# A change to a kernel

A Trainium2 kernel in raw Bass. Each change is traced through the code before it is run; then its result is given, and at the end why.

## The inputs

From the reference program:

~~~python
D_MODEL = 1024
BATCH = 1
SEQ = 256
DEPTH = 2
DEC_BATCH = 8
DEC_SEQ = 1
PAST_LEN = 2048
PAGE_SIZE = 128
D_A = D_MODEL // 2
D_B = D_MODEL // 2
CONV_A = 3
CONV_B = 31
D_IN = 3 * D_A + 2 * D_B
POOL_WINDOWS = (2, 4, 8, 16)
N_POOL = len(POOL_WINDOWS)
POOL_GROUP = D_MODEL // N_POOL
POOL_CTX = max(POOL_WINDOWS) - 1
D_FF = 2816
N_EXPERTS = 8
TOP_K = 2
D_FF_EXPERT = 3584
MOE_BLOCK = 128
N_EVEN = (DEPTH + 1) // 2
N_ODD = DEPTH // 2
EPS = 1e-6
kernel_name = "hybrid_conv_pool_moe_adaln_step"
_drawn_inputs = setup_inputs
def setup_inputs(seed: int = 0) -> dict:
    key = jax.random.key(seed)
    ks = jax.random.split(key, 32)
    f32 = jnp.float32
    nrm = lambda k, s, sc: jax.random.normal(k, s, f32) * sc
    D = D_MODEL
    return {
        "x_prompt": nrm(ks[0], (BATCH, SEQ, D), 1.0),
        "x_sample": nrm(ks[1], (DEC_BATCH, DEC_SEQ, D), 1.0),
        "state_a": nrm(ks[2], (N_EVEN, DEC_BATCH, CONV_A - 1, D_A), 1.0),
        "state_b": nrm(ks[3], (N_EVEN, DEC_BATCH, CONV_B - 1, D_B), 0.5),
        "state_c": nrm(ks[4], (N_ODD, DEC_BATCH, POOL_CTX, D), 1.0),
        "c_prompt": nrm(ks[5], (BATCH, D), 1.0),
        "c_sample": nrm(ks[6], (DEC_BATCH, D), 1.0),
        "w_ada": nrm(ks[7], (DEPTH, D, 6 * D), 0.5 * D ** -0.5),
        "b_ada": nrm(ks[8], (DEPTH, 6 * D), 0.02),
        "norm_mix": 1.0 + nrm(ks[9], (DEPTH, D), 0.02),
        "norm_ffn": 1.0 + nrm(ks[10], (DEPTH, D), 0.02),
        "norm_out": 1.0 + nrm(ks[11], (D,), 0.02),
        "w_in": nrm(ks[12], (N_EVEN, D, D_IN), D ** -0.5),
        "w_conv_a": nrm(ks[13], (N_EVEN, CONV_A, D_A), CONV_A ** -0.5),
        "w_conv_b": nrm(ks[14], (N_EVEN, CONV_B, D_B), CONV_B ** -0.5),
        "b_conv_b": nrm(ks[15], (N_EVEN, D_B), 0.02),
        "ln_b_g": 1.0 + nrm(ks[16], (N_EVEN, D_B), 0.02),
        "ln_b_b": nrm(ks[17], (N_EVEN, D_B), 0.02),
        "w_out": nrm(ks[18], (N_EVEN, D_A + D_B, D), (D_A + D_B) ** -0.5),
        "w_ffn_gate": nrm(ks[19], (N_EVEN, D, D_FF), D ** -0.5),
        "w_ffn_up": nrm(ks[20], (N_EVEN, D, D_FF), D ** -0.5),
        "w_ffn_down": nrm(ks[21], (N_EVEN, D_FF, D), D_FF ** -0.5),
        "w_pool": nrm(ks[22], (N_ODD, N_POOL, POOL_GROUP, POOL_GROUP), POOL_GROUP ** -0.5),
        "pool_scale": 1.0 + nrm(ks[23], (N_ODD, D), 0.1),
        "w_router": nrm(ks[24], (N_ODD, D, N_EXPERTS), D ** -0.5),
        "b_router": nrm(ks[25], (N_ODD, N_EXPERTS), 0.01),
        "w_exp_gate": nrm(ks[26], (N_ODD, N_EXPERTS, D, D_FF_EXPERT), D ** -0.5),
        "w_exp_up": nrm(ks[27], (N_ODD, N_EXPERTS, D, D_FF_EXPERT), D ** -0.5),
        "w_exp_down": nrm(ks[28], (N_ODD, N_EXPERTS, D_FF_EXPERT, D), D_FF_EXPERT ** -0.5),
    }
def setup_inputs(seed=0):
    import zlib
    import numpy as np
    out = dict(_drawn_inputs(seed))
    spreads = {}
    factors = {'norm_out': 22.027,
     'b_conv_b': 8.0,
     'ln_b_g': 24.739,
     'ln_b_b': 27.187,
     'norm_ffn': 5.357,
     'pool_scale': 9.843,
     'b_router': 8.0}
    for name, (base, spread) in spreads.items():
        noise = np.random.default_rng([zlib.crc32(name.encode()), seed]).standard_normal(out[name].shape)
        drawn = base * np.exp(spread * noise) if base else spread * noise
        out[name] = __import__('jax').numpy.asarray(drawn.astype(out[name].dtype))
    for name, factor in factors.items():
        out[name] = (out[name] * factor).astype(out[name].dtype)
    return out
~~~

## The kernel

This version passes the check below. Parts that the changes do not touch are left out, as marked.

~~~python
from contextlib import ExitStack
import concourse.bass as bass
from concourse import mybir
F32 = mybir.dt.float32
I32 = mybir.dt.int32
ALU = mybir.AluOpType
ACT = mybir.ActivationFunctionType
ENG = mybir.EngineType
AX_X = mybir.AxisListType.X
P = 128
D = 1024
DT = D // P
NP = 256
NS = 8
NT = NP + NS
# ... lines 16 to 18 left out
KA, KB = 3, 31
WINDOWS = (2, 4, 8, 16)
CTX = max(WINDOWS) - 1
DFF = 2816
FT = DFF // P
NE = 8
# ... lines 25 to 37 left out
ROLES = ("large", "small")
# ... lines 39 to 42 left out
PAIRS = NE // 2
# ... lines 44 to 46 left out
GMAX = BOTH // GRP
DQ = D // QUAD
# ... lines 49 to 75 left out
        elif i in (2, 4):
# ... lines 77 to 90 left out
    for kind, s, order in PHASES:
# ... lines 92 to 101 left out
LOADS, PAIR_SPAN = pair_loads()
# ... lines 103 to 109 left out
def weight_stream(w_ada, w_in, w_out, w_gate, w_up, w_down, w_pool):
    units = []
    def block(w, c0, cols=BLK):
        rows = w.shape[0] // P
# ... lines 114 to 116 left out
    for step in schedule():
        if step[0] == "ada":
            _, layer, sb, k = step
            units.append((w_ada[layer][k * P:(k + 1) * P, sb * SUPER:(sb + 1) * SUPER]
                          .rearrange("p (k n) -> p k n", k=4), 4, BLK))
        elif step[0] in ("in", "down"):
# ... lines 123 to 125 left out
        elif step[0] in ("gate", "up"):
# ... lines 127 to 140 left out
def bank_uses():
# ... lines 142 to 147 left out
    for step in schedule():
# ... lines 149 to 158 left out
        elif step[0] == "ada":
            if step[3] == 0:
                u.append((f"acc{step[1]}_{step[2]}", 7))
        elif step[0] == "turn":
            u.append((f"turn{step[1]}_{step[2]}", 6))
        elif step[0] == "in":
            tiles(f"in{step[1]}_{t}" for t in range(4))
# ... lines 166 to 174 left out
        elif step[0] in ("gate", "up"):
            tiles(f"{step[0]}{t}" for t in ffn_tiles(step[1]))
        elif step[0] in ("ln_sum", "ln_ssq"):
            u.append((step[0], 2 if step[0] == "ln_sum" else 1))
        elif step[0] == "new_ab":
            tiles(["new_a_prompt", "new_a_sample", "new_b_prompt", "new_b_sample"])
# ... lines 181 to 188 stand in the diff
        seen[b] += 1
        plan[label] = (b, seen[b])
    return plan, seen
def build(nc, x_prompt, x_sample, state_a, state_b, state_c, c_prompt, c_sample, w_ada, b_ada, norm_mix,
          norm_ffn, norm_out, w_in, w_conv_a, w_conv_b, b_conv_b, ln_b_g, ln_b_b, w_out, w_ffn_gate,
          w_ffn_up, w_ffn_down, w_pool, pool_scale, w_router, b_router, w_exp_gate, w_exp_up, w_exp_down,
          y_prompt, y_sample, new_a_prompt, new_a_sample, new_b_prompt, new_b_sample, new_c_prompt,
          new_c_sample):
# ... lines 197 to 199 left out
    plan, bank_total = bank_uses()
    with ExitStack() as ctx:
        def sb(name, shape, dt=F32):
            return ctx.enter_context(nc.sbuf_tensor(name, shape, dt))
        def sem(name):
            return ctx.enter_context(nc.semaphore(name))
        bank = [ctx.enter_context(nc.psum_tensor(f"bank{b}", [P, 512], F32)) for b in range(8)]
        filled = [sem(f"bank{b}_filled") for b in range(8)]
        emptied = [sem(f"bank{b}_emptied") for b in range(8)]
# ... lines 209 to 212 left out
        ROWS = sb("ROWS", [P, 3072])
        HT = sb("HT", [P, DT * NT])
        BIG = sb("BIG", [P, FT * NT])
        MIX = sb("MIX", [P, 4224])
# ... lines 217 to 235 left out
        sq = cut(ROWS, 0, DT, NT)
# ... lines 237 to 257 left out
        out_rows = cut(MIX, 0, GMAX, DQ)
# ... lines 259 to 261 left out
        COND = sb("COND", [P, 2444])
# ... lines 263 to 266 left out
        ones = cut(COND, 1092, P)
        before = cut(COND, 1220, P)
# ... lines 269 to 283 left out
        order = cut(BIG, 4224, NE, NE)
        moved = cut(BIG, 4224 + 64, 6, NE, NE)
        pm_sorted = cut(BIG, 4224 + 64 + 384, 3, 2 * NE)
        y_rows = h_rows
        ident = sb("ident", [P, P])
# ... lines 289 to 326 left out
        pm = sb("pm", [P, 3, 2 * NE])
# ... lines 328 to 330 left out
        flag = sb("flag", [P, 2 * NE + 1], I32)
        pm_rows = nc.dram_tensor("pm_rows", [2 * NE, NT], F32).ap()
        s = {}
        def on(name):
            if name not in s:
                s[name] = sem(name)
            return s[name]
# ... lines 338 to 347 left out
        def window(eng, i, d0, d1):
            w, dst, src = WINDOWS[i], bufs[i % 2], bufs[(i + 1) % 2]
            if i == 0:
                eng.tensor_copy(dst[:, d0:d1, 16:17], hT[:, d0:d1, 0:1])
                return eng.tensor_tensor(dst[:, d0:d1, 17:], hT[:, d0:d1, 1:NP], hT[:, d0:d1, 0:NP - 1], ALU.add)
            back = 16 - w // 2
            return eng.tensor_tensor(dst[:, d0:d1, 16:], src[:, d0:d1, 16:], src[:, d0:d1, back:back + NP], ALU.add)
        def head(i):
            w, here = WINDOWS[i], slice(2 * i, 2 * i + 2)
            first = bufs[i % 2][:, here, 16:16 + w - 1]
            return nc.vector.scalar_tensor_tensor(first, first, float(w), share[:, 0:w - 1].unsqueeze(1).to_broadcast([P, 2, w - 1]),
                                          ALU.mult, ALU.mult)
        def difference(i):
# ... lines 361 to 369 stand in the diff
            eng.br(loop)
# ... lines 371 to 377 stand in the diff
            with nc.body(f"{tag}_not_thin", valid_engines=[kind]):
                eng.br_lt(form, SLIM, on_true=f"{tag}_narrow", on_false=f"{tag}_mid")
            for name, groups in VARIANTS:
                with nc.body(f"{tag}_{name}", valid_engines=[kind]):
                    if name != "narrow":
                        turn_back = eng.mark_branch_hint_location()
                    body(ps * PAIRS + j, j, groups)
                    nc.regs_alu(step, step, 1, op=ALU.add)
                    done = end if name == "mid" else f"{tag}_{name}_done"
                    eng.br_lt(step, PAIRS, on_true=loop, on_false=done).branch_hint(turn_back)
                if name != "mid":
                    with nc.body(done, valid_engines=[kind]):
                        eng.br(end)
# ... lines 391 to 393 left out
        def _(sp):
# ... lines 395 to 443 left out
            def first_pair_loads():
# ... lines 445 to 448 left out
                small = expert_at(1)
# ... lines 450 to 461 left out
            with sp.If(passes == 2):
                with sp.Fori(0, PAIRS) as i:
                    pair_units(expert_at(i * 2), expert_at(i * 2 + 1), (i + PAIRS) * PAIR_LOADS)
                sp.wait_ge(on("small_out_done"), 2 * PAIRS)
            sp.wait_ge(on("small_out_done"), PAIRS)
            sp.dma_start(out_gain, norm_out.unsqueeze(0).to_broadcast([P, D])).then_inc(on("out_gain_loaded"), 16)
# ... lines 468 to 474 left out
        def _(pool):
            g = nc.gpsimd
            chain = [0]
            def link(ins):
                chain[0] += 1
                ins.then_inc(on("pool_chain"), 1)
                pool.wait_ge(on("pool_chain"), chain[0])
# ... lines 482 to 496 left out
            for i, w in enumerate(WINDOWS):
# ... lines 498 to 502 left out
            g.affine_select(out=ident[:], in_=ident[:], compare_op=ALU.not_equal, fill=1.0, base=0,
# ... lines 504 to 519 left out
            g.memset(up_b[:, :, 0:KB - 1], 0.0).then_inc(on("pads_ready"), 1)
            def sample_mod(n):
                pool.wait_ge(on("gain_ready"), n + 1)
                if n:
                    pool.wait_ge(on("x_ready"), n * DT)
# ... lines 525 to 534 stand in the diff
                link(g.tensor_tensor(hs, hs, rstd[:, NP:NT].unsqueeze(1).to_broadcast([P, DT, NS]), ALU.mult))
                g.tensor_tensor(hs, hs, shift_of(n)[:, :, 1:NC], ALU.add).then_inc(on("hs_ready"), 1)
            def add_squares(n):
                for d in range(1, DT):
                    pool.wait_ge(on("sq_ready"), n * DT + d + 1)
                    ins = g.tensor_tensor(sq[:, 0, :], sq[:, 0, :], sq[:, d, :], ALU.add)
                    if d < DT - 1:
                        link(ins)
                ins.then_inc(on("squares_added"), 1)
            def pool_samples():
                pool.wait_ge(on("hs_ready"), 3)
# ... lines 546 to 565 stand in the diff
            g.iota(slot_row[:, 0:WIDE].bitcast(I32), [[-1, WIDE]], base=WIDE, channel_multiplier=0).then_inc(on("slots_i"), 1)
            g.iota(slot_row[:, WIDE:BOTH].bitcast(I32), [[1, SMALL]], base=1, channel_multiplier=0).then_inc(on("slots_i"), 1)
            pool.wait_ge(on("slots_i"), 2)
            g.tensor_copy(slot_row, slot_row.bitcast(I32)).then_inc(on("slots_ready"), 1)
        @block.scalar
        def _(act):
            a = nc.scalar
            chain = [0]
            def link(ins):
                chain[0] += 1
                ins.then_inc(on("act_chain"), 1)
                act.wait_ge(on("act_chain"), chain[0])
            def wait_bank(label):
                b, n = plan[label]
                act.wait_ge(filled[b], n)
                return bank[b]
            def empty(label, ins):
                ins.then_inc(emptied[plan[label][0]], 1)
            def landed(label):
                act.wait_ge(emptied[plan[label][0]], plan[label][1])
# ... lines 586 to 589 left out
            act.dma_start(b_rt[:], b_router.to_broadcast([P, NE])).then_inc(on("router_loaded"), 16)
# ... lines 591 to 594 left out
            def squares(n):
                a.preload_act_table_set("natural_log_exp_and_others")
                if n == 0:
                    act.wait_ge(on("x0_ready"), 1)
                    a.activation(sq.rearrange("p t n -> p (t n)"), xT[:].rearrange("p t n -> p (t n)"), ACT.Square,
                                 scale=ROOT_MEAN).then_inc(on("sq_ready"), DT)
                    return
                for d in range(DT):
                    act.wait_ge(on("x_ready"), (n - 1) * DT + d + 1)
                    a.activation(sq[:, d, :], xT[:, d, :], ACT.Square, scale=ROOT_MEAN).then_inc(on("sq_ready"), 1)
            def root_mean(n):
                label = f"ssq{n}"
                empty(label, a.activation(rstd[:], wait_bank(label)[:, 0:NT], ACT.Ln, bias=eps[:]))
                landed(label)
                a.activation(rstd[:], rstd[:], ACT.Exp, scale=-0.5).then_inc(on("rstd_ready"), 1)
            def shifts(n):
                for d in range(DT):
                    act.wait_ge(on("scaled"), n * DT + d + 1)
                    a.activation(hT[:, d, 0:NP], hT[:, d, 0:NP], ACT.Identity,
                                 bias=shift_of(n)[:, d, 0:1]).then_inc(on("h_ready"), 1)
# ... lines 615 to 630 left out
            def ada_copy(layer, sb):
                if layer or sb:
                    before_it = f"turn{layer}_{sb - 1}" if sb else f"turn{layer - 1}_{SUPERS - 1}"
                    act.wait_ge(filled[plan[before_it][0]], plan[before_it][1])
# ... lines 635 to 640 left out
            act.dma_start(new_c_sample[0, :, 0:CTX - 1, :], state_c[0, :, 1:CTX, :]).then_inc(on("stored"), 16)
# ... lines 642 to 674 left out
            root_mean(1)
            shifts(1)
            def store_new_ab():
                for i, (label, rows, dst) in enumerate((
                        ("new_a_prompt", KA - 1, new_a_prompt[0, 0]), ("new_a_sample", NS, new_a_sample[0, :, KA - 2, :]),
                        ("new_b_prompt", KB - 1, new_b_prompt[0, 0]), ("new_b_sample", NS, new_b_sample[0, :, KB - 2, :]))):
                    b, n = plan[label]
                    empty(label, a.activation(new_rows[0:rows, i, :], wait_bank(label)[0:rows, :], ACT.Copy))
                    act.wait_ge(emptied[b], n)
                    act.dma_start(dst, new_rows[0:rows, i, :]).then_inc(on("new_stored"), 16)
                act.dma_start(state_c_rows[0:NS * CTX, :], state_c[0].rearrange("b k d -> (b k) d")).then_inc(on("state_c_loaded"), 16)
# ... lines 686 to 697 left out
                empty(f"state_c{j}", a.activation(dst, src, ACT.Copy))
            act.wait_ge(on("new_stored"), 4 * 16)
            squares(2)
            root_mean(2)
# ... lines 702 to 712 stand in the diff
                    label = f"rows{t}{h}"
                    empty(label, a.activation(h_rows[0:n, t, h * 512:(h + 1) * 512], wait_bank(label)[0:n, :], ACT.Copy))
            rows(0)
            rows(1)
# ... lines 717 to 719 left out
            rows(2)
            def take_batch(p, groups):
                here = slice(columns_of("large", groups[0] - 1), columns_of("small", groups[1]))
                for b in GATHER_BANKS:
                    act.wait_ge(on("gathered"), p * 4 + (b + 1))
                    src = bank[b][:, 0:2 * BOTH].rearrange("p (t n) -> p t n", t=2)[:, :, here]
                    a.activation(xg[:, 2 * b:2 * b + 2, here], src, ACT.Copy).then_inc(on("xg_ready"), 1)
            def pair_scalar(p, j, groups):
                take_batch(p, groups)
                for s in range(2):
                    for role, n in zip(ROLES, groups):
                        most, half = MOST[role], HALVES[role][s]
                        cols = SPLIT[half][1]
                        for g in range(n):
                            act.wait_ge(on(f"{role}_gate_done"), p * 2 * most + (s * most + g + 1))
                            a.activation(hidT[role, half][g], bank[GATE_BANKS[role][g]][:, 0:cols],
                                         ACT.Silu).then_inc(on(f"{role}_silu"), step_of(g, n, most))
                act.wait_ge(on("large_out_done"), p + 1)
                for i in range(0, groups[0], 4):
                    n = min(2, groups[0] - i)
                    ins = a.activation(out_rows[:, i:i + n, :], bank[OUT_BANKS["large"][i // 2]][:, 0:n * DQ]
# ... lines 741 to 749 left out
            act.dma_start(new_c_prompt[0, 0], new_c_rows[0:CTX, 0, :]).then_inc(on("new_stored"), 16)
            act.dma_start(new_c_sample[0, :, CTX - 1, :], new_c_rows[0:NS, 1, :]).then_inc(on("new_stored"), 16)
# ... lines 752 to 754 left out
            for i, dst in enumerate((posb, wgtb)):
                spread = pm_rows[i * NE:(i + 1) * NE, :].rearrange("e n -> (e n)").unsqueeze(0)
                act.dma_start(dst.rearrange("p e n -> p (e n)"),
                              spread.to_broadcast([P, NE * NT])).then_inc(on("tables_spread"), 16)
# ... lines 759 to 777 left out
        def _(dve):
            v = nc.vector
            chain = [0]
            def link(ins):
                chain[0] += 1
                ins.then_inc(on("dve_chain"), 1)
                dve.wait_ge(on("dve_chain"), chain[0])
            def wait_bank(label):
                b, n = plan[label]
                dve.wait_ge(filled[b], n)
                return bank[b]
            def empty(label, ins):
                ins.then_inc(emptied[plan[label][0]], 1)
            def landed(label):
                dve.wait_ge(emptied[plan[label][0]], plan[label][1])
            dve.sem_inc(on("x_updated"), DT)
# ... lines 794 to 800 left out
            def make_gain(n, norm):
                v.scalar_tensor_tensor(gain[:, n], scale_of(n), 1.0, norm.unsqueeze(2).to_broadcast([P, DT, NC]),
                                       ALU.add, ALU.mult).then_inc(on("gain_ready"), 1)
# ... lines 804 to 813 left out
            def root_mean(n):
                dve.wait_ge(on("rstd_ready"), n + 1)
            def scaled(n):
                for d in range(DT):
                    v.scalar_tensor_tensor(hT[:, d, 0:NP], xT[:, d, 0:NP], gain[:, n, d, 0:1], rstd[:, 0:NP],
                                           ALU.mult, ALU.mult).then_inc(on("scaled"), 1)
# ... lines 820 to 824 left out
            def block_residual(name, n, g):
                for d in range(DT):
                    label = f"{name}{d}"
                    src = wait_bank(label)
                    v.tensor_tensor(tmp8[:, d, :], src[:, NP:NT], g[:, d, 1:NC], ALU.mult).then_inc(on("samples_scaled"), 1)
# ... lines 830 to 832 left out
                    v.tensor_tensor(xT[:, d, NP:NT], xT[:, d, NP:NT], tmp8[:, d, :], ALU.add).then_inc(on("x_ready"), 1)
# ... lines 834 to 840 left out
            last = KB - 1
# ... lines 842 to 858 left out
            v.tensor_tensor(yb[:, :, NP:NT], yb[:, :, NP:NT], prod_b[:, :, :, last], ALU.add).then_inc(on("conv_b_samples"), 1)
            def mixer_a():
# ... lines 861 to 879 left out
                v.tensor_reduce(a_c[:, :, NP:NT], tmp_a, AX_X, ALU.add).then_inc(on("mixer_a_done"), 1)
# ... lines 881 to 902 left out
            for t in range(CT):
                label = f"in0_{t}"
                empty(label, v.tensor_tensor(mixed[t], wait_bank(label)[:, 0:NT], a_c[:, t, :], ALU.mult))
# ... lines 906 to 908 left out
            for t in range(CT):
                ins = v.scalar_tensor_tensor(yb[:, t, :], src[:, 0:NT], -1.0 / DA, yb[:, t, :], ALU.mult, ALU.add)
# ... lines 911 to 916 left out
            for t in range(CT):
                v.tensor_tensor(yb[:, t, :], yb[:, t, :], rstd[:], ALU.mult).then_inc(on("ln_scaled"), 1)
            block_residual("out", 1, gate_of(0))
            root_mean(1)
            scaled(1)
            for i in range(FFN_STEPS):
                for t in ffn_tiles(i):
                    label = f"up{t}"
                    src = wait_bank(label)
                    gb, gn = plan[f"gate{t}"]
                    dve.wait_ge(emptied[gb], gn)
                    empty(label, v.tensor_tensor(hid0[:, t, :], src[:, 0:NT], hid0[:, t, :], ALU.mult))
# ... lines 929 to 932 left out
            link(v.tensor_tensor(gate_s[:], gate_of(2), v_scale.unsqueeze(2).to_broadcast([P, DT, NC]), ALU.mult))
            for j in range(2):
                b, n = plan[f"state_c{j}"]
                dve.wait_ge(emptied[b], n)
            for i, w in enumerate(WINDOWS):
                st = st_c[:, 2 * i:2 * i + 2, :, CTX - (w - 1):].rearrange("p t b k -> p (t b) k")
                ins = v.tensor_reduce(st_sum[:, 2 * i:2 * i + 2, :].rearrange("p t b -> p (t b)"), st, AX_X, ALU.add)
            link(ins)
# ... lines 941 to 963 stand in the diff
            make_gain(3, v_ffn[:, 1])
            for j in range(2):
# ... lines 966 to 971 stand in the diff
            brt = b_rt[:].unsqueeze(1).to_broadcast([P, 2, NE])
            dve.wait_ge(on("router_loaded"), 2 * 16)
            v.tensor_tensor(lg[:, 0:2, :], src[:, 0:2 * NE].rearrange("p (t e) -> p t e", e=NE), brt, ALU.add)
            empty("logits", v.tensor_tensor(lg[0:NS, 2, :], src[0:NS, 2 * NE:3 * NE], b_rt[0:NS, :], ALU.add))
            landed("logits")
            wide3 = stat[:].unsqueeze(2).to_broadcast([P, 3, NE])
            link(v.tensor_reduce(stat[:], lg[:], AX_X, ALU.max))
            v.tensor_tensor(lg[:], lg[:], wide3, ALU.subtract).then_inc(on("centred_logits"), 1)
            dve.wait_ge(on("centred_logits"), 1)
            for t in range(3):
                mine = lg[:, t, :].unsqueeze(2).to_broadcast([P, NE, NE])
                other = lg[:, t, :].unsqueeze(1).to_broadcast([P, NE, NE])
# ... lines 984 to 986 left out
            link(v.tensor_tensor(beats[:, :, :, 1, :], beats[:, :, :, 1, :],
                                 tri[:].unsqueeze(1).to_broadcast([P, 3, NE, NE]), ALU.mult))
            link(v.tensor_reduce(mask[:].rearrange("p t e -> p (t e)"),
                                 beats.rearrange("p t e a f -> p (t e) (a f)"), AX_X, ALU.add))
            v.scalar_tensor_tensor(mask[:], mask[:], 2.0, valid[:], ALU.is_lt, ALU.mult).then_inc(on("mask_ready"), 1)
            dve.wait_ge(on("mask_ready"), 1)
            dve.wait_ge(on("exp_ready"), 1)
            link(v.tensor_tensor(pr[:], pr[:], mask[:], ALU.mult))
            link(v.tensor_reduce(stat[:], pr[:], AX_X, ALU.add))
            link(v.scalar_tensor_tensor(stat[:], valid[:, :, 0], 1.0, stat[:], ALU.is_lt, ALU.add))
            link(v.reciprocal(stat[:], stat[:]))
            src = wait_bank("positions")
            link(v.scalar_tensor_tensor(pm[:, :, 0:NE], src[:, 0:3 * NE].rearrange("p (t e) -> p t e", e=NE), 1.0,
                                        mask[:], ALU.add, ALU.mult))
            v.tensor_tensor(pm[:, :, NE:2 * NE], pr[:], wide3, ALU.mult)
            empty("positions", v.tensor_copy(keys[:, 1, :], src[:, 3 * NE:4 * NE]))
            landed("positions")
            link(v.tensor_tensor(rank[:], keys[:, 1, :], lead[:], ALU.add))
            mine = rank[:].unsqueeze(2).to_broadcast([P, NE, NE])
            other = rank[:].unsqueeze(1).to_broadcast([P, NE, NE])
            v.tensor_tensor(beats[:, 0, :, 0, :], other, mine, ALU.is_gt)
            link(v.tensor_tensor(beats[:, 0, :, 1, :], other, mine, ALU.is_equal))
            link(v.tensor_tensor(beats[:, 0, :, 1, :], beats[:, 0, :, 1, :], tri[:], ALU.mult))
# ... lines 1010 to 1020 stand in the diff
            v.tensor_copy(excess[:, 0, :], sorted_keys[:, 1, :])
            link(v.tensor_tensor(excess[:, 1, :], sorted_keys[:, 1, :], caps[:], ALU.subtract))
            link(v.tensor_reduce(stat[:, 0:1], excess[:, 1, :], AX_X, ALU.max))
            link(v.tensor_tensor(excess[:], excess[:], fits[:].unsqueeze(1).to_broadcast([P, 2, NE]), ALU.is_gt))
            link(v.tensor_tensor(excess[:], excess[:], forms[:].unsqueeze(1).to_broadcast([P, 2, NE]), ALU.mult))
            v.tensor_reduce(flag_f[:, 0:NE].rearrange("p (a j) -> p a j", a=2),
                            excess[:].rearrange("p a (j r) -> p a j r", r=2), AX_X, ALU.add)
# ... lines 1028 to 1033 stand in the diff
            def pick_matrix(p):
                for t in range(3):
                    for r, here in enumerate((slice(0, WIDE), slice(WIDE, BOTH))):
                        ins = v.tensor_scalar(pick[t][:, here], slot_row[:, here], pos_tab[:, t, bass.ds(p * 2 + r, 1)], None,
                                              ALU.is_equal)
# ... lines 1039 to 1045 left out
            passes = dve.value_load(flag[0:1, 2 * NE:2 * NE + 1], min_val=1, max_val=2)
            def pair_vector(p, j, groups):
                for r, (role, n) in enumerate(zip(ROLES, groups)):
                    i = j * 2 + r
                    for g in range(n):
                        v.scalar_tensor_tensor(place[r * MOST["large"] + g], posb[:, bass.ds(i, 1), :].rearrange("p o n -> p (o n)"),
                                               slot_col[:, r, bass.ds(pass_now[0], 1), g:g + 1].rearrange("p a b -> p (a b)"),
                                               wgtb[:, bass.ds(i, 1), :].rearrange("p o n -> p (o n)"),
                                               ALU.is_equal, ALU.mult).then_inc(on("place_ready"), step_of(g, n, MOST[role]))
                dve.wait_ge(on("gathered"), p * 4 + 4)
                pick_matrix(p + 1)
                for s in range(2):
                    for role, n in zip(ROLES, groups):
                        most, half = MOST[role], HALVES[role][s]
                        cols = SPLIT[half][1]
                        for g in range(n):
# ... lines 1062 to 1064 left out
                            v.tensor_tensor(here, bank[GATE_BANKS[role][g]][:, 0:cols], here, ALU.mult).then_inc(on(f"{role}_hid"), step_of(g, n, most))
# ... lines 1066 to 1073 left out
                for h in range(2):
                    for i in range(QUAD):
                        dve.wait_ge(on("scattered"), p * DT + (h * QUAD + i + 1))
                        residual(2 * i + h, bank[PLACE_BANKS[h][i]], gate_of(3)).then_inc(on("x_updated"), 1)
                dve.wait_ge(on("x_updated"), p * DT + 2 * DT)
# ... lines 1079 to 1087 left out
            for t in range(3):
                n = TILES[t][1]
                dve.wait_ge(on("y_root"), t + 1)
                for h in range(2):
                    here = slice(h * 512, (h + 1) * 512)
                    v.scalar_tensor_tensor(y_rows[0:n, t, here], bank[TAIL_BANKS[2 * t + h]][0:n, :], out_root[0:n, t, 1:2],
                                           out_gain[0:n, here], ALU.mult, ALU.mult).then_inc(on("y_made"), 1)
        @block.tensor
        def _(pe):
            t_ = nc.tensor
            next_unit = [0]
            def claim(label):
                b, n = plan[label]
                if n > 1:
                    pe.wait_ge(emptied[b], n - 1)
                return bank[b]
            def fill(label, ins):
                ins.then_inc(filled[plan[label][0]], 1)
# ... lines 1106 to 1116 left out
            def cond():
# ... lines 1118 to 1123 left out
                pe.wait_ge(emptied[plan["cond"][0]], plan["cond"][1])
# ... lines 1125 to 1151 left out
            def column_sums(label, src, ready=None):
                b = claim(label)
                for t in range(CT):
                    if ready:
                        pe.wait_ge(on(ready), t + 1)
                    ins = t_.matmul(b[:, 0:NT], ones[:], src[:, t, :], start=(t == 0), stop=(t == CT - 1))
# ... lines 1158 to 1164 stand in the diff
                    pe.wait_ge(on("sq_ready"), DT)
                    for d in range(DT):
                        ins = t_.matmul(b[:, 0:NT], ones[:], sq[:, d, :], start=(d == 0), stop=(d == DT - 1))
                fill(f"ssq{n}", ins)
            def ada(layer, sb, k):
                label = f"acc{layer}_{sb}"
                b = claim(label) if k == 0 else bank[plan[label][0]]
                w = unit()
                for j in range(4):
                    ins = t_.matmul(b[32 * j:32 * j + 32, :], csT[:, k, :], w[:, j, :],
                                    start=(k == 0), stop=(k == DT - 1), skip_group_check=True)
# ... lines 1176 to 1179 left out
            def ada_turn(layer, sb):
                acc, label = f"acc{layer}_{sb}", f"turn{layer}_{sb}"
                pe.wait_ge(emptied[plan[acc][0]], plan[acc][1])
                b = claim(label)
                for f in range(4):
                    ins = t_.transpose(b[:, f * P:(f + 1) * P], ada_part[:, f * P:(f + 1) * P], ident[:])
# ... lines 1186 to 1212 left out
            def h_ready(n):
                def ready(k):
                    if k == 0:
                        pe.wait_ge(on("hs_ready"), n + 1)
                    pe.wait_ge(on("h_ready"), n * DT + k + 1)
                return ready
            def hid0_ready(k):
                bk, n = plan[f"up{k}"]
                pe.wait_ge(emptied[bk], n)
            def ya_ready(k):
                for t in range(k + 1):
                    bk, n = plan[f"in0_{t}"]
                    pe.wait_ge(emptied[bk], n)
# ... lines 1226 to 1281 left out
            def new_c(what, c0, n):
                for j in range(2):
                    label = f"new_c_{what}{j}"
                    b = claim(label)
                    for t in range(4):
                        ins = t_.transpose(b[0:n, t * P:(t + 1) * P], hT[:, 4 * j + t, c0:c0 + n], ident[:])
                        if (what, j, t) == ("prompt", 0, 0):
                            ins.then_inc(ring_used, 1)
                    fill(label, ins)
            pe.wait_ge(on("hs_ready"), 3)
            pe.wait_ge(on("h_ready"), 3 * DT)
            pe.wait_ge(on("ends_ready"), 1)
            w = unit()
            for d in range(DT):
# ... lines 1296 to 1298 left out
                b = claim(f"pool{d}")
                for k in range(2):
                    ins = t_.matmul(b[:, 0:NT], w[:, 2 * g + k, (d % 2) * P:(d % 2 + 1) * P], diff[:, 2 * g + k, :],
                                    start=(k == 0), stop=(k == 1))
# ... lines 1303 to 1311 stand in the diff
            for k in range(DT):
                pe.wait_ge(on("h_ready"), 3 * DT + k + 1)
                ins = t_.matmul(b[0:NE, 0:NT], router[:, k, :], hT[:, k, :], start=(k == 0), stop=(k == DT - 1))
            fill("logits_t", ins)
            def rows(t):
                c0, n = TILES[t]
                for h in range(2):
                    label = f"rows{t}{h}"
                    b = claim(label)
                    for k in range(4):
                        ins = t_.transpose(b[0:n, k * P:(k + 1) * P], hT[:, 4 * h + k, c0:c0 + n], ident[:])
                    fill(label, ins)
            rows(0)
            bt, nt = plan["logits_t"]
            pe.wait_ge(emptied[bt], nt)
            b = claim("logits")
            for t, (c0, n) in enumerate(TILES):
                ins = turn(b[0:n, t * NE:(t + 1) * NE], pmT[0:NE, c0:c0 + n], NE)
            fill("logits", ins)
            rows(1)
            rows(2)
            pe.wait_ge(on("mask_ready"), 1)
            b = claim("positions")
            t_.matmul(b[:, 0:3 * NE], before[:], mask[:].rearrange("p t e -> p (t e)"), start=True, stop=False,
                      skip_group_check=True)
            for r in range(3):
                n = 3 - r
                ins = t_.matmul(b[:, (r + 1) * NE:4 * NE].rearrange("p (a e) -> p a e", a=n), ones[:],
# ... lines 1340 to 1355 stand in the diff
                lo, hi = columns_of("large", groups[0] - 1), columns_of("small", groups[1])
                pe.wait_ge(on("pick_ready"), p + 1)
                for b in GATHER_BANKS:
                    pe.wait_ge(on("x_updated"), p * DT + (b + 1))
                    for i in range(2):
                        d = 2 * b + i
                        for t in range(3):
                            ins = t_.matmul(bank[b][:, i * BOTH + lo:i * BOTH + hi], h_rows[:, t, d * P:(d + 1) * P],
                                            pick[t][:, lo:hi], start=(i == 0 and t == 0), stop=(t == 2), skip_group_check=True)
                    ins.then_inc(on("gathered"), 1)
            def pair_tensor(p, j, groups):
                next_load = [0]
                count = dict(zip(ROLES, groups))
                def load(parts):
                    n = next_load[0]
                    next_load[0] += 1
                    _, _, _, start, size = LOADS[n]
# ... lines 1373 to 1375 left out
                def turn_hid(role, s, g):
                    pe.wait_ge(on(f"{role}_hid"), p * 2 * MOST[role] + (s * MOST[role] + g + 1))
                    b = bank[GATE_BANKS[role][g]]
                    half = HALVES[role][s]
                    tiles = SPLIT[half][1] // P
                    for i in range(tiles):
                        ins = t_.transpose(b[:, i * P:(i + 1) * P], hidT[role, half][g][:, i::tiles], ident[:])
                    ins.then_inc(on(f"{role}_turned"), step_of(g, count[role], MOST[role]))
                def bank_free(role, kind, s, g):
# ... lines 1385 to 1389 left out
                    elif role == "small":
                        pe.wait_ge(on("x_updated"), p * DT + DT)
                    elif g < 4:
                        pe.wait_ge(on("xg_ready"), p * 4 + (g + 1))
                    else:
                        pe.wait_ge(on("x_updated"), p * DT + 5)
                def expand(role, kind, s, k):
# ... lines 1397 to 1400 left out
                    for g in range(groups):
# ... lines 1402 to 1404 left out
                        for i in range(QUAD):
                            ins = t_.matmul(bank[GATE_BANKS[role][g]][i * GRP:(i + 1) * GRP, 0:cols],
# ... lines 1407 to 1409 left out
                        if k == DT - 1:
                            ins.then_inc(on(f"{role}_{kind}_done"), step_of(g, groups, MOST[role]))
                def down(role, s, u):
                    groups, most, half = count[role], MOST[role], HALVES[role][s]
# ... lines 1414 to 1419 stand in the diff
                        for g in range(groups):
                            if first and jj == 0:
                                pe.wait_ge(on(f"{role}_hidT"), p * 2 * most + (most + g + 1))
                            b = bank[OUT_BANKS[role][g // 2]]
                            for i in range(QUAD):
                                ins = t_.matmul(b[i * GRP:(i + 1) * GRP, (g % 2) * DQ:(g % 2 + 1) * DQ],
                                                hidT[role, half][g][:, c0:c0 + GRP], w[:, jj, i * DQ:(i + 1) * DQ],
                                                start=bool(first and jj == 0 and g % 2 == 0),
                                                stop=bool(last and jj == parts - 1), skip_group_check=True)
                                if jj == 0 and g == 0 and i == 0:
                                    ins.then_inc(ring_used, 1)
                    if last:
                        ins.then_inc(on(f"{role}_out_done"), 1)
                gather(p, groups)
                large, small = ([[(role, s, g) for g in range(count[role])] for s in range(2)] for role in ROLES)
                turns = {("small", "up", 0, 6): large[0][:3], ("small", "up", 0, 7): large[0][3:],
                         ("large", "gate", 1, 2): small[0],
                         ("small", "up", 1, 6): large[1][:3], ("small", "up", 1, 7): large[1][3:],
                         ("large", "down", 0, 2): small[1]}
                for kind, s, order in PHASES:
                    left = {"L": 0, "S": 0}
                    for letter in order:
                        role, i = ("large" if letter == "L" else "small"), left[letter]
                        left[letter] += 1
                        if kind == "down":
                            i += DOWN_LOADS[HALVES[role][s]][0]
                        for turned in turns.get((role, kind, s, i), ()):
                            turn_hid(*turned)
                        if kind == "down":
                            down(role, s, i)
                        else:
                            expand(role, kind, s, i)
                pe.wait_ge(on("place_ready"), p * GMAX + GMAX)
                pe.wait_ge(on("large_rows_ready"), p * 2 + 2)
                for h in range(2):
                    for role in ROLES:
                        for g in range(count[role]):
                            if (h, role, g) == (0, "small", 0):
                                pe.wait_ge(on("small_rows_ready"), p + 1)
                            at = g + (L if role == "small" else 0)
                            for i in range(QUAD):
                                ins = t_.matmul(bank[PLACE_BANKS[h][i]][:, 0:NT],
                                                out_rows[i * GRP:(i + 1) * GRP, at, h * P:(h + 1) * P],
                                                place[at][i * GRP:(i + 1) * GRP, :], start=(role == "large" and g == 0),
                                                stop=(role == "small" and g == count["small"] - 1))
                                if (h, role, g, i) == (0, "large", 0, 0):
# ... lines 1466 to 1471 stand in the diff
                c0, n = TILES[t]
                for k in rows:
                    ins = t_.transpose(bank[TAIL_BANKS[2 * t + h]][0:n, k * P:(k + 1) * P], xT[:, 4 * h + k, c0:c0 + n],
                                       ident[:])
                return ins
            for first, rows in enumerate(((0, 2), (1, 3))):
                pe.wait_ge(on("x_updated"), passes * (PAIRS * DT) + (first + 1) * QUAD)
                for t in range(2):
                    for h in range(2):
                        ins = turn_back(t, h, rows)
                        if first:
                            ins.then_inc(on("y_turned"), 1)
            pe.wait_ge(on("samples_added"), passes * PAIRS)
# ... lines 1485 to 1508 left out
~~~

## The check

Each version is built for the chip and then run in the instruction-level simulator with its race detector on. The run must end, and the outputs must be finite and agree with the reference within bounds. A version can fail by a data race, a semaphore race, a deadlock, NaN or inf, wrong values, a read of memory that it has not written, or a refusal by the build. The simulator fills memory that was never written with NaN and refuses most reads of bytes that still belong to an earlier tile. The race detector takes semaphore waits and drains, with what follows from them, as order. Queue order serves between TensorE's matmuls and transposes, except in the row-tile case below; on another engine it does not order a compute instruction's write after an earlier compute instruction's read, whatever the distance. It also counts as data races, when nothing orders them, two engines on one PSUM bank and 32-partition quadrant, reads included; two matmuls from different row tiles of one tiling mode into one bank and quadrant; and two Pool instructions in which different Q7 cores both read or both write the same 16 partitions, the cores being counted from each operand's start partition. A wait on an engine's compute instruction covers its earlier compute instructions. Most reads of SBUF or PSUM bytes last written under another tensor's name are refused, padding included.

## Change 1, to the kernel above

~~~diff
--- before.py
+++ after.py
@@ -181,8 +181,8 @@
         elif step[0] == "state_c":
             tiles(["state_c0", "state_c1"])
     u += [(f"pool{d}", d % 6) for d in range(DT)]
-    u += [("new_c_prompt0", 7), ("new_c_prompt1", 3), ("new_c_sample0", 4), ("new_c_sample1", 5), ("ssq3", 2)]
-    u += [("logits_t", 6), ("logits", 7)] + [(f"rows{t}{h}", 2 * t + h) for t in range(3) for h in range(2)]
+    u += [("new_c_sample0", 4), ("new_c_sample1", 5), ("ssq3", 2), ("new_c_prompt0", 7), ("new_c_prompt1", 3)]
+    u += [("logits_t", 6), ("logits", 2)] + [(f"rows{t}{h}", (0, 1, 7, 3, 4, 5)[2 * t + h]) for t in range(3) for h in range(2)]
     u += [("positions", 6), ("turned", 7)]
     seen, plan = [0] * 8, {}
     for label, b in u:
@@ -361,9 +361,12 @@
             w, here = WINDOWS[i], slice(2 * i, 2 * i + 2)
             return nc.vector.scalar_tensor_tensor(diff[:, here, 0:NP], bufs[i % 2][:, here, 16:], 1.0 / w, hT[:, here, 0:NP],
                                           ALU.mult, ALU.subtract)
+        next_form = nc.alloc_registers("pe_next_form", engines=[ENG.PE])
         def each_pair(eng, kind, tag, ps, body):
             step = nc.alloc_registers(f"{tag}_pair", engines=[kind])
             nc.regs_mov(step, 0)
+            if kind == ENG.PE:
+                nc.regs_mov(next_form, eng.value_load(flag[0:1, bass.ds(ps * PAIRS, 1)], min_val=0, max_val=3))
             loop, end = f"{tag}_pairs", f"{tag}_pairs_end"
             if kind == ENG.PE:
                 eng.addr_align(256, offset=72, max_nops=0)
@@ -371,7 +374,10 @@
             with nc.body(loop, valid_engines=[kind]):
                 turn_back = eng.mark_branch_hint_location()
                 j = nc.snap(step, min_val=0, max_val=PAIRS - 1)
-                form = eng.value_load(flag[0:1, bass.ds(ps * PAIRS + j, 1)], min_val=0, max_val=3)
+                if kind == ENG.PE:
+                    form = nc.snap(next_form, min_val=0, max_val=NE)
+                else:
+                    form = eng.value_load(flag[0:1, bass.ds(ps * PAIRS + j, 1)], min_val=0, max_val=3)
                 eng.br_eq(form, SLIM, on_true=f"{tag}_slim", on_false=f"{tag}_not_slim")
             with nc.body(f"{tag}_not_slim", valid_engines=[kind]):
                 eng.br_eq(form, THIN, on_true=f"{tag}_thin", on_false=f"{tag}_not_thin")
@@ -525,10 +531,9 @@
                 else:
                     pool.wait_ge(on("x0_ready"), 1)
                 if n == 3:
-                    for what in ("prompt", "sample"):
-                        for j in range(2):
-                            b, m = plan[f"new_c_{what}{j}"]
-                            pool.wait_ge(filled[b], m)
+                    for j in range(2):
+                        b, m = plan[f"new_c_sample{j}"]
+                        pool.wait_ge(filled[b], m)
                 hs = hT[:, :, NP:NT]
                 link(g.tensor_tensor(hs, xT[:, :, NP:NT], gain[:, n, :, 1:NC], ALU.mult))
                 pool.wait_ge(on("rstd_ready"), n + 1)
@@ -546,20 +551,12 @@
                 ends = diff[:, :, NP:NT]
                 link(g.tensor_tensor(ends, hT[:, :, NP:NT], own_share[:].unsqueeze(2).to_broadcast([P, DT, NS]), ALU.mult))
                 g.tensor_tensor(ends, ends, st_sum[:], ALU.add).then_inc(on("ends_ready"), 1)
-            def pool_widest():
-                last = len(WINDOWS) - 1
-                pool.wait_ge(on("margins_ready"), 1)
-                pool.wait_ge(on("h_ready"), 3 * DT)
-                for i in range(last):
-                    link(window(g, i, 2 * last, DT))
-                window(g, last, 2 * last, DT).then_inc(on("widest_summed"), 1)
             for n in range(4):
-                if n:
+                if n in (1, 2):
                     add_squares(n)
                 sample_mod(n)
                 if n == 2:
                     pool_samples()
-                    pool_widest()
             pool.wait_ge(filled[plan["ssq3"][0]], plan["ssq3"][1])
             g.memset(h_rows[:, 2, :], 0.0).then_inc(on("rows_cleared"), 1)
             pool.wait_ge(filled[plan["pool7"][0]], plan["pool7"][1])
@@ -702,11 +699,11 @@
             shifts(2)
             ada_copy(1, 2)
             squares(3)
+            root_mean(3)
+            shifts(3)
             for j in range(2):
                 label = f"new_c_prompt{j}"
                 empty(label, a.activation(new_c_rows[0:CTX, 0, j * 512:(j + 1) * 512], wait_bank(label)[0:CTX, :], ACT.Copy))
-            root_mean(3)
-            shifts(3)
             def rows(t):
                 n = TILES[t][1]
                 for h in range(2):
@@ -941,23 +938,23 @@
             v.tensor_tensor(st_sum[:], st_sum[:], st_share[:].unsqueeze(2).to_broadcast([P, DT, NS]), ALU.mult)
             block_residual("down", 2, gate_of(1))
             for buf in (sumA, sumB):
-                ins = v.memset(buf[:, :, 0:16], 0.0)
-            ins.then_inc(on("margins_ready"), 1)
+                v.memset(buf[:, :, 0:16], 0.0)
             root_mean(2)
             scaled(2)
             dve.wait_ge(on("h_ready"), 3 * DT)
-            widest = 2 * (len(WINDOWS) - 1)
             def narrower(i):
                 link(head(i))
                 difference(i).then_inc(on("diff_ready"), 1)
             link(window(v, 0, 0, 2))
             narrower(0)
-            link(window(v, 0, 2, widest))
-            link(window(v, 1, 2, widest))
+            link(window(v, 0, 2, DT))
+            link(window(v, 1, 2, 4))
             narrower(1)
-            link(window(v, 2, 4, widest))
+            link(window(v, 1, 4, DT))
+            link(window(v, 2, 4, 6))
             narrower(2)
-            dve.wait_ge(on("widest_summed"), 1)
+            link(window(v, 2, 6, DT))
+            link(window(v, 3, 6, DT))
             narrower(3)
             block_residual("pool", 3, gate_s)
             add_ada(1, 2)
@@ -966,6 +963,8 @@
                 label = f"new_c_sample{j}"
                 empty(label, v.tensor_copy(new_c_rows[0:NS, 1, j * 512:(j + 1) * 512], wait_bank(label)[0:NS, :]))
             root_mean(3)
+            for j in range(2):
+                wait_bank(f"new_c_prompt{j}")
             scaled(3)
             empty("logits_t", v.tensor_copy(pmT[0:NE, :], wait_bank("logits_t")[0:NE, 0:NT]))
             src = wait_bank("logits")
@@ -1010,11 +1009,6 @@
             link(v.tensor_reduce(rank[:], beats[:, 0].rearrange("p e a f -> p e (a f)"), AX_X, ALU.add))
             link(v.tensor_tensor(order, rank[:].unsqueeze(1).to_broadcast([P, NE, NE]),
                                  rank_at[:].unsqueeze(2).to_broadcast([P, NE, NE]), ALU.is_equal))
-            link(v.tensor_tensor(moved, pm[:].rearrange("p t (a e) -> p (t a) e", a=2).unsqueeze(2)
-                                 .to_broadcast([P, 6, NE, NE]), order.unsqueeze(1).to_broadcast([P, 6, NE, NE]), ALU.mult))
-            v.tensor_reduce(pm_sorted.rearrange("p t (a e) -> p (t a) e", a=2), moved, AX_X,
-                            ALU.add).then_inc(on("pm_ready"), 1)
-            dve.wait_ge(on("pm_ready"), 1)
             link(v.tensor_tensor(moved[:, 0:2], keys[:].unsqueeze(2).to_broadcast([P, 2, NE, NE]),
                                  order.unsqueeze(1).to_broadcast([P, 2, NE, NE]), ALU.mult))
             link(v.tensor_reduce(sorted_keys[:], moved[:, 0:2], AX_X, ALU.add))
@@ -1028,6 +1022,11 @@
             v.tensor_copy(flag_f[:, NE:2 * NE], sorted_keys[:, 0, :])
             link(v.tensor_scalar(flag_f[:, 2 * NE:2 * NE + 1], stat[:, 0:1], 0.0, 1.0, ALU.is_gt, ALU.add))
             v.tensor_copy(flag[:], flag_f[:]).then_inc(on("flags_ready"), 1)
+            link(v.tensor_tensor(moved, pm[:].rearrange("p t (a e) -> p (t a) e", a=2).unsqueeze(2)
+                                 .to_broadcast([P, 6, NE, NE]), order.unsqueeze(1).to_broadcast([P, 6, NE, NE]), ALU.mult))
+            v.tensor_reduce(pm_sorted.rearrange("p t (a e) -> p (t a) e", a=2), moved, AX_X,
+                            ALU.add).then_inc(on("pm_ready"), 1)
+            dve.wait_ge(on("pm_ready"), 1)
             v.tensor_copy(pos_tab[:, :, 0:NE], pm_sorted[:, :, 0:NE])
             link(v.tensor_tensor(pos_tab[:, :, NE:2 * NE], pm_sorted[:, :, 0:NE],
                                  caps[:].unsqueeze(1).to_broadcast([P, 3, NE]), ALU.subtract))
@@ -1158,7 +1157,11 @@
                 fill(label, ins)
             def squares_sum(n):
                 b = claim(f"ssq{n}")
-                if n:
+                if n == 3:
+                    for d in range(DT):
+                        pe.wait_ge(on("sq_ready"), n * DT + d + 1)
+                        ins = t_.matmul(b[:, 0:NT], ones[:], sq[:, d, :], start=(d == 0), stop=(d == DT - 1))
+                elif n:
                     pe.wait_ge(on("squares_added"), n)
                     ins = t_.matmul(b[:, 0:NT], ones[:], sq[:, 0, :], start=True, stop=True)
                 else:
@@ -1303,9 +1306,15 @@
                     if d == 0 and k == 0:
                         frees(ins)
                 fill(f"pool{d}", ins)
-            new_c("prompt", NP - CTX, CTX)
             new_c("sample", NP, NS)
             squares_sum(3)
+            new_c("prompt", NP - CTX, CTX)
+            def keep_on(times):
+                for _ in range(times):
+                    t_.matmul(bank[0][:, 0:P], ident[:], ones[:], start=True, stop=True, skip_group_check=True)
+            b0, n0 = plan["rows00"]
+            pe.wait_ge(emptied[b0], n0 - 1)
+            keep_on(10)
             pe.wait_ge(on("hs_ready"), 4)
             pe.wait_ge(on("router_loaded"), 2 * 16)
             b = claim("logits_t")
@@ -1340,16 +1349,18 @@
                                 mask[:, r, :].unsqueeze(1).to_broadcast([P, n, NE]), start=False, stop=(r == 2),
                                 skip_group_check=True)
             fill("positions", ins)
+            pe.wait_ge(emptied[0], bank_total[0])
+            keep_on(10)
             pe.wait_ge(on("pm_ready"), 1)
             b = claim("turned")
             for t, (c0, n) in enumerate(TILES):
                 ins = turn(b[0:2 * NE, c0:c0 + n], pm_sorted[0:n, t, :], n)
             fill("turned", ins)
+            keep_on(8)
             for bk in range(7):
                 pe.wait_ge(emptied[bk], bank_total[bk])
             pe.wait_ge(on("flags_ready"), 1)
             passes = pe.value_load(flag[0:1, 2 * NE:2 * NE + 1], min_val=1, max_val=2)
-            pe.wait_ge(emptied[7], bank_total[7])
             ring_flat = ring[:].rearrange("p s n -> p (s n)")
             L, S = MOST["large"], MOST["small"]
             def gather(p, groups):
@@ -1414,6 +1425,8 @@
                     parts = DOWN_PARTS[u]
                     n, w = load(parts)
                     first, last = u == DOWN_LOADS[half][0] and not s, u == DOWN_LOADS[half][-1] and s
+                    if first and role == "small":
+                        pe.wait_ge(emptied[7], bank_total[7])
                     for jj in range(parts):
                         at = (u // 2, 2 * (u % 2) + jj) if half == 0 else (u - 8, jj)
                         c0 = at[1] * P + at[0] * GRP
@@ -1466,6 +1479,10 @@
                                     ins.then_inc(ring_used, 1)
                                 if role == "small" and g == count["small"] - 1:
                                     ins.then_inc(on("scattered"), 1)
+                pe.wait_ge(on("x_updated"), p * DT + DT + 1)
+                for _ in range(3):
+                    t_.matmul(bank[0][:, 0:512], ident[:], out_rows[:, 0:2, :].rearrange("p t n -> p (t n)"), start=True,
+                              stop=True, skip_group_check=True)
             with pe.Fori(0, passes) as ps:
                 each_pair(pe, ENG.PE, "pe", ps, pair_tensor)
             def turn_back(t, h, rows):
~~~

### Trace

1. The hunks in order.
 - `bank_uses`: reorders `new_c_*`/`ssq3`; moves `logits` from bank 7 to 2 and `rows10` from 2 to 7.
 - `each_pair`: new PE register `next_form`, and `form` for PE taken from it.
 - Pool `sample_mod(3)`: waits only on the `new_c_sample` banks.
 - Pool: `pool_widest` is removed, and `add_squares` runs for n = 1, 2 only.
 - ACT: `root_mean(3)`, `shifts(3)` move ahead of the `new_c_prompt` copies.
 - DVE: takes over the widest windows; waits on `new_c_prompt` before `scaled(3)`; flags come before `pm_sorted`.
 - PE: `squares_sum(3)` sums eight tiles; `keep_on` writes bank 0; the wait on `emptied[7]` moves into `down`; three filler matmuls end each pair.

2. Bank plan. Bank 2 now takes `ssq3`, then `logits`; PE issues `squares_sum(3)` and later `claim("logits")`, the list order. Bank 7 takes `new_c_prompt0`, `rows10`, `turned`, and PE issues them so. Banks 4 and 5 take `new_c_sample*` before `rows2*`. `rows(0)` precedes `logits`, but on different banks. Does ACT's new order lock? `root_mean(3)` needs `ssq3`, which PE fills before `new_c_prompt`. `scaled(3)` waits for `filled` of the prompt banks, which PE reaches without `scaled(3)`. ACT's prompt copies come after `shifts(3)`, and PE's next claim of bank 7 is `rows10`, which is later. No cycle.

3. Overwrites of `hT`. Prompt columns are rewritten by `scaled(3)`, and `wait_bank(f"new_c_prompt{j}")` on DVE precedes it. Sample columns are rewritten on Pool after `filled` of the `new_c_sample` banks. `shifts(3)` waits on `scaled`. Pool no longer reads prompt `hT`, so that read also disappears. Each rewrite has its own wait.

4. `squares_sum(3)`: the wait is `sq_ready` at 24 + d + 1. `squares(0)` gives 8 and each later n gives 8, so the values are 25 to 32. The accumulation runs start at d = 0 to stop at d = 7, in bank 2. Pool leaves `sq` alone for n = 3. The count agrees.

5. Windows on DVE. `bufs[i % 2]` is sumA for i = 0 and 2. After `window(v,0,2,DT)`, `window(v,1,2,4)` and `window(v,1,4,DT)` read `src` from sumA. `window(v,2,4,6)` reads sumB rows 4:6, written by the link before it. `window(v,2,6,DT)` and `window(v,3,6,DT)` follow, then `head(3)` on sumB. Every window call is inside `link`, which waits. The margin memsets are on DVE, and later linked waits cover earlier DVE instructions. Previously the first windows also followed the memsets on this engine, and `dve.wait_ge(on("h_ready"), 3 * DT)` needs ACT shifts that wait on DVE's `scaled`, issued after the memsets. That covers them.

6. `pm_sorted` after the flags. `moved[:, 0:2]` is read by a linked reduce, then the larger product into `moved` follows. Its read of `pm` comes after the earlier links. `pm_ready` still increments once, and PE waits for 1 before `turned`. Closed.

7. `keep_on`. The first call waits `emptied[b0] >= n0 - 1`, so the previous reader of bank 0 is done; `rows00` is next on PE. The second waits for `bank_total[0]`. The third follows on the same queue. All are full-height matmuls, in order on TensorE. The pair fillers wait for `x_updated` at `p * DT + DT + 1`. The start value is DT, so for p = 0 that is 9, the first residual of this pair. `gather` uses p * DT + 1 for bank 0 in the next pair, which is the same event. `out_rows[:, 0:2, :]` is 512 columns and was under `large_rows_ready` already; the next ACT write waits for `large_out_done`, later on PE. The filler is closed.

8. The wait on `emptied[7]` is now at the first small `down`. Could an earlier matmul use bank 7 while `turned` is read? The bank tables are left out. If ACT drains `turned`, `xg_ready` also covers it, as ACT takes batches later. The printed lines do not show a conflict.

9. `next_form`. The only writer printed is
 `nc.regs_mov(next_form, eng.value_load(flag[0:1, bass.ds(ps * PAIRS, 1)], ...))`, ahead of the loop. In the loop, PE executes `form = nc.snap(next_form, ...)`. Is the register reloaded between pairs? The loop body is `body(...)`, `nc.regs_alu(step, step, 1, ...)` and `br_lt`; none touches `next_form`. `pair_tensor` gains only the bank 7 wait and the fillers. The name is new, so an unchanged, omitted line cannot write it. Trips with ps = 0: j = 0 uses flag[0], j = 1 uses flag[0], j = 3 uses flag[0]. ACT and DVE still load flag[0], flag[1], flag[3]. The bound `max_val=NE` also fits a register meant to receive a look-ahead word, flag[4], which holds an expert number.

10. Does a wrong form matter? `form` selects `groups` per variant, from sums over `excess` for each sorted pair. The pairs hold experts of different token counts, so equal flags for all four would be an accident of the data. Suppose pair 0 has the most groups and pair 1 fewer. DVE writes `place[...]` for g < n only and ACT copies `out_rows` for its own groups only, while PE's scatter runs over its larger `count[role]`. The extra group multiplies pair 0's `out_rows` by pair 0's `place`, left in the buffers, and so adds those tokens again.

11. Does the mismatch hang? `step_of(g, n, most)` is used on both sides so that each phase totals `most`: `place_ready` is waited at `p * GMAX + GMAX` whatever n is. PE's waits of s * most + g + 1 are met by the last, larger step. So counts survive, and no wait is left open. With PE the wider side, its extra reads are of old data written in earlier, ordered pairs, which gives no race. With PE the narrower side, groups are skipped in the scatter, and ACT and DVE read gate banks that PE did not fill in that pair; a race there is possible.

12. Weighing. Steps 2 to 7 close on printed waits; step 8 is left to omitted tables. Step 9 is certain in code, and it does harm whenever the pairs' flags differ, which the form mechanism is built for. Stale finite buffers and balanced semaphore totals point to finite but wrong sums in y; a data race for a narrower PE comes second. The forecast is wrong values.

Verdict before the run: it gives wrong values (chance of passing: 8 in 100).

### Result

The version read memory that it had not written, or went out of bounds.

~~~text
RuntimeError: Attempt to read data for psum tensor bank4 (id: 5) accessed memory that's partially uninitialized
~~~

## Why change 1 failed

Another version passed the same check. Against the failing version:

~~~diff
--- before.py
+++ after.py
@@ -1462,6 +1462,7 @@
                             down(role, s, i)
                         else:
                             expand(role, kind, s, i)
+                nc.regs_mov(next_form, pe.value_load(flag[0:1, bass.ds(p + 1, 1)], min_val=0, max_val=NE))
                 pe.wait_ge(on("place_ready"), p * GMAX + GMAX)
                 pe.wait_ge(on("large_rows_ready"), p * 2 + 2)
                 for h in range(2):
~~~

The only printed writer of `next_form` is `nc.regs_mov(next_form, eng.value_load(flag[0:1, bass.ds(ps * PAIRS, 1)], min_val=0, max_val=3))`, ahead of the loop. PE's `form = nc.snap(next_form, min_val=0, max_val=NE)` therefore repeats pair 0's form for all four pairs of a pass, while the other engines still load `flag[ps * PAIRS + j]`.

The message names a read of PSUM, and PE has no PSUM read, so the reader is ACT or DVE. Likely, in a later pair, that engine's `groups` for one role exceeded PE's. PE left part of bank4 unwritten, and `step_of` had still brought the semaphores to their totals, so the waits passed. Whether the read was a gate bank or an out bank is not shown: the bank tables and flag values are left out.

The repair's `nc.regs_mov(next_form, pe.value_load(flag[0:1, bass.ds(p + 1, 1)], min_val=0, max_val=NE))` reloads the word in each pair's body. That cures the mismatch. Before the change PE loaded its flag inside the loop.

The deciding rule comes from the code: engines sharing a pair's banks must use one form. The written-bits rule is the checker's. A chip would be harmed too (not run): the skill's PSUM page says nothing resets PSUM data within a process, so the read would return stale values, and with PE the narrower side groups are skipped in the scatter, so their tokens are left out of y.

The trace in hindsight. Step 9 found the stale register, and step 11 named the narrower PE and "gate banks that PE did not fill in that pair". Step 11 then allowed only "a race there is possible" and never asked whether those bytes had ever been written. Step 10 followed the wider PE, assumed without any flag values, and step 12 took its forecast of wrong values from it. PE reads no PSUM, so only the narrower case can meet written-bits on a PSUM read, as in the message.

The printed plan gave a hint: bank 4's `pool4` fills columns 0:NT, which is 264, and `new_c_sample0` and `rows20` fill only 8 partitions. A later read of more columns could reach unwritten bytes; earlier uses are partly left out.

Step 9 also misread the flag layout: `flag_f[:, 0:NE]` holds forms, so flag[4] is the second pass's first form. The look-ahead that leaves the forms is flag[8], from `sorted_keys[:, 0, :]`.

To carry over. When a per-trip load is hoisted into a register read ahead, check that the body rewrites the register every trip. If engines can then disagree on a count, test the consumer-wider case for PSUM bytes the producer never wrote.
